# A change to a kernel

A Trainium2 kernel in Tile for eight cores. Each change is traced through the code before it is run; then its result is given, and at the end why.

## The inputs

From the reference program:

~~~python
D_MODEL = 1024
BATCH = 1
SEQ = 512
DEPTH = 2
DEC_BATCH = 1
DEC_SEQ = 256
PAST_LEN = 128
N_META = 16
BLOCK = 128
WINDOW = 128
N_HEADS = 8
N_KV_HEADS = 2
GQA_GROUP = N_HEADS // N_KV_HEADS
HEAD_DIM = 64
Q_DIM = N_HEADS * HEAD_DIM
KV_DIM = N_KV_HEADS * HEAD_DIM
POOL_DIM = D_MODEL // 2
POOL_WINDOWS = (2, 4, 8, 16)
N_POOL_GROUPS = len(POOL_WINDOWS)
POOL_GROUP = POOL_DIM // N_POOL_GROUPS
IN_DIM = Q_DIM + 2 * KV_DIM + POOL_DIM
MIX_DIM = Q_DIM + POOL_DIM
N_FOURIER_GROUPS = 4
FOURIER_GROUP = D_MODEL // N_FOURIER_GROUPS
D_FF = 2816
N_EVEN = (DEPTH + 1) // 2
N_ODD = DEPTH // 2
EPS = 1e-6
NEG_INF = -1e30
kernel_name = "hybrid_bidir_swa_pool_fnet_encoder"
_drawn_inputs = setup_float32
def setup_float32(seed: int = 0) -> dict:
    key = jax.random.key(0)
    ks = jax.random.split(key, 20)
    f32 = jnp.float32
    def nrm(k, shape, scale):
        return jax.random.normal(k, shape, f32) * scale
    def gain(k, shape):
        return 1.0 + 0.02 * jax.random.normal(k, shape, f32)
    return {
        "x_prompt": nrm(ks[0], (BATCH, SEQ, D_MODEL), 1.0),
        "x_sample": nrm(ks[1], (DEC_BATCH, DEC_SEQ, D_MODEL), 1.0),
        "meta_tokens": nrm(ks[2], (N_META, D_MODEL), 1.0),
        "norm_ffn1": gain(ks[3], (DEPTH, D_MODEL)),
        "ffn1_w_gate": nrm(ks[4], (DEPTH, D_MODEL, D_FF), D_MODEL ** -0.5),
        "ffn1_w_up": nrm(ks[5], (DEPTH, D_MODEL, D_FF), D_MODEL ** -0.5),
        "ffn1_w_down": nrm(ks[6], (DEPTH, D_FF, D_MODEL), D_FF ** -0.5),
        "norm_mix": gain(ks[7], (DEPTH, D_MODEL)),
        "w_in_ap": nrm(ks[8], (N_EVEN, D_MODEL, IN_DIM), D_MODEL ** -0.5),
        "attn_sink": nrm(ks[9], (N_EVEN, N_HEADS), 0.5),
        "pool_w": nrm(ks[10], (N_EVEN, N_POOL_GROUPS, POOL_GROUP, POOL_GROUP), POOL_GROUP ** -0.5),
        "pool_scale": gain(ks[11], (N_EVEN, POOL_DIM)),
        "w_out_ap": nrm(ks[12], (N_EVEN, MIX_DIM, D_MODEL), MIX_DIM ** -0.5),
        "w_out_fourier": nrm(ks[13], (N_ODD, D_MODEL, D_MODEL), D_MODEL ** -0.5),
        "norm_ffn2": gain(ks[14], (DEPTH, D_MODEL)),
        "ffn2_w_gate": nrm(ks[15], (DEPTH, D_MODEL, D_FF), D_MODEL ** -0.5),
        "ffn2_w_up": nrm(ks[16], (DEPTH, D_MODEL, D_FF), D_MODEL ** -0.5),
        "ffn2_w_down": nrm(ks[17], (DEPTH, D_FF, D_MODEL), D_FF ** -0.5),
        "norm_final": gain(ks[18], (D_MODEL,)),
    }
def setup_float32(seed=0):
    import zlib
    import numpy as np
    out = dict(_drawn_inputs(seed))
    spreads = {}
    factors = {'norm_ffn1': 5.222,
     'norm_mix': 3.657,
     'attn_sink': 60.352,
     'pool_scale': 5.024,
     'norm_ffn2': 6.078,
     'norm_final': 8.391}
    for name, (base, spread) in spreads.items():
        noise = np.random.default_rng([zlib.crc32(name.encode()), seed]).standard_normal(out[name].shape)
        drawn = base * np.exp(spread * noise) if base else spread * noise
        out[name] = __import__('jax').numpy.asarray(drawn.astype(out[name].dtype))
    for name, factor in factors.items():
        out[name] = (out[name] * factor).astype(out[name].dtype)
    return out
def setup_inputs():
    return {k: jnp.asarray(v).astype(jnp.bfloat16) for k, v in setup_float32(0).items()}
~~~

## The kernel

This version passes the check below. Parts that the changes do not touch are left out, as marked.

~~~python
import math
import ml_dtypes
import numpy as np
# ... lines 4 to 9 stand in the diff
AF = mybir.ActivationFunctionType
ALU = mybir.AluOpType
ALL = ("core_a", "core_b", "hbm")
GROUPS = [list(range(8))]
EPS = 1e-6
D = 1024
FF = 352
MT = [(0, 128), (128, 128), (256, 96)]
CH = [
    dict(name="P1", seq=0, pos=0, T=256, tiles=[(0, 128), (128, 128)]),
    dict(name="P2", seq=0, pos=256, T=272, tiles=[(0, 128), (128, 128), (256, 16)]),
    dict(name="S", seq=1, pos=0, T=272, tiles=[(0, 128), (128, 128), (256, 16)]),
]
SEQS = [528, 272]
SEQ_TILES = [[(128 * i, min(128, L - 128 * i)) for i in range((L + 127) // 128)] for L in SEQS]
def input_shard_spec():
    return {
        "x_prompt": (None, None, ALL),
        "ffn1_w_gate": (None, None, ALL),
        "ffn1_w_up": (None, None, ALL),
        "ffn1_w_down": (None, ALL, None),
        "ffn2_w_gate": (None, None, ALL),
        "ffn2_w_up": (None, None, ALL),
        "ffn2_w_down": (None, ALL, None),
        "norm_mix": (None, ALL),
        "norm_ffn2": (None, ALL),
        "norm_final": (ALL,),
        "attn_sink": (None, ALL),
        "w_out_ap": (None, None, ALL),
        "w_out_fourier": (None, None, ALL),
    }
def _bf(a):
    return np.ascontiguousarray(np.asarray(a, dtype=np.float64).astype(np.float32).astype(ml_dtypes.bfloat16))
def _dft(n, rows, cols, scale, fn):
    k = (np.outer(rows, cols) % n).astype(np.float64)
    return fn(2 * np.pi * k / n) * scale
def _consts():
    c = {}
    c["ident"] = _bf(np.eye(128))
    p = np.arange(128)[:, None]
    col = np.arange(384)[None, :]
    dist = np.abs(p + 128 - col)
    c["pdist"] = _bf(np.where(dist <= 128, dist.astype(np.float64), 1e36))
    c["slopes"] = np.ascontiguousarray(np.tile((2.0 ** -(np.arange(8) + 1.0))[:, None, None], (1, 128, 1)).astype(np.float32))
    fr = np.arange(256)
    cf = _dft(256, fr, fr, 1.0 / 16.0, np.cos).reshape(2, 128, 256)
    sf = _dft(256, fr, fr, 1.0 / 16.0, np.sin).reshape(2, 128, 256)
    half_cs = np.stack([cf, sf]).transpose(2, 0, 1, 3)[:, :, :, :128].reshape(128, 512)
    dsel = np.zeros((128, 2, 4, 4))
# ... lines 59 to 71 left out
    nt = sum(len(x) for x in SEQ_TILES)
# ... lines 73 to 90 left out
def kernel(tc, ins, outs):
# ... lines 92 to 94 left out
    def pool(name, bufs, psum=False):
        cm = tc.psum_pool(name=name, bufs=bufs) if psum else tc.sbuf_pool(name=name, bufs=bufs)
        pools.append(cm)
        return cm.__enter__()
    P = pool("persist", 1)
# ... lines 100 to 107 left out
    def load(name, shape, dt, src, eng=None, tag=None):
        t = P.tile(shape, dt, name=name, tag=tag, bufs=3) if tag else P.tile(shape, dt, name=name)
        dma(t[:], src, eng)
        return t
    def x_rows(ch, off, n):
        src = ins["x_sample"]
        a = ch["pos"] + off
        parts = []
        if a < 16:
            parts.append((0, 16 - a, ins["meta_tokens"][a:16, :]))
            parts.append((16 - a, n - (16 - a), src[0, 0 : a + n - 16, :]))
        else:
            parts.append((0, n, src[0, a - 16 : a - 16 + n, :]))
        return parts
    xt = {}
    def load_x(ci):
        for ti, (o, n) in enumerate(CH[ci]["tiles"]):
            t = X.tile([128, D], BF, name="xt", tag="xt", bufs=6)
            for p0, pn, src in x_rows(CH[ci], o, n):
                dma(t[p0 : p0 + pn, :], src)
            xt[ci, ti] = t
    wg, wu, wd = {}, {}, {}
    def load_w(f, l, which):
        k = (f, l)
        if which == "g":
            wg[k] = load("wg%d%d" % k, [128, 8, FF], BF, ins["ffn%d_w_gate" % f][l].rearrange("(k p) f -> p k f", p=128), tag="wg")
        elif which == "u":
            wu[k] = load("wu%d%d" % k, [128, 8, FF], BF, ins["ffn%d_w_up" % f][l].rearrange("(k p) f -> p k f", p=128), tag="wu")
        else:
            t = P.tile([128, 3, D], BF, name="wd%d%d" % k, tag="wd", bufs=3)
            src = ins["ffn%d_w_down" % f][l]
            dma(t[:, 0:2, :], src[0:256, :].rearrange("(k p) f -> p k f", p=128))
            dma(t[0:96, 2, :], src[256:352, :])
# ... lines 141 to 148 left out
    G_MIX, G_F2, G_FIN, G_PS = [8, 9], [10, 11], 12, 13
    load_x(2)
    dma(ident[:], cst["ident"][:, :], nc.scalar)
    dma(grow[:], ins["norm_ffn1"][0].rearrange("(k p) -> k p", p=128), nc.scalar)
# ... lines 153 to 158 left out
    xp = ins["x_prompt"][0]
# ... lines 160 to 164 left out
    dma(xs[0][0:16, 0, :], ins["meta_tokens"][:, bass.ds(pid_s * 128, 128)])
    load_w(1, 0, "d")
    nc.gpsimd.dma_start(out=growb[0:2, :], in_=ins["norm_mix"][:, :])
    nc.gpsimd.dma_start(out=growb[2:4, :], in_=ins["norm_ffn2"][:, :])
    nc.gpsimd.dma_start(out=growb[4:5, :], in_=ins["norm_final"][:].rearrange("(o p) -> o p", o=1))
    nc.gpsimd.dma_start(out=growb[5:9, :], in_=ins["pool_scale"][0].rearrange("(g p) -> g p", p=128))
# ... lines 171 to 175 left out
    hb = [P.tile([128, 8, c["T"] + 4], BF, name="hb" + c["name"]) for c in CH]
# ... lines 177 to 191 left out
    def merge(old):
        new = bg[:]
        del bg[:]
        while old or new:
            if old:
                bg.append(old.pop(0))
            if new:
                bg.append(new.pop(0))
# ... lines 200 to 220 left out
    def finish_stats(ci):
        owner.append(ci)
        r = W.tile([128, 3], F32, name="rt", tag="rt%d" % ci, bufs=2)
        rh = W.tile([128, 3], BF, name="rh", tag="rh%d" % ci, bufs=2)
        rtok[ci] = (r, rh)
        bg.extend(rsqrt_steps(vt[ci], [rh, r]))
    def seed_stats(ci, src):
        bg.append(lambda: nc.vector.tensor_scalar(vt[ci][:], src[:], 1.0 / D, EPS, op0=ALU.mult, op1=ALU.add))
# ... lines 229 to 241 left out
    for t in sst:
        nc.vector.memset(t[:], 0.0)
    def pro_square(ci, ti):
        n = CH[ci]["tiles"][ti][1]
        x = xt[ci, ti]
        junk = W2.tile([128, D], BF, name="junk", tag="junk")
        if ti == 0:
            nc.vector.tensor_tensor_reduce(junk[:n, :], x[:n, :], x[:n, :], 1.0, 0.0, ALU.mult, ALU.add, sst[ci][:n, ti : ti + 1])
        else:
            nc.scalar.activation(junk[:n, :], x[:n, :], AF.Square, accum_out=sst[ci][:n, ti : ti + 1])
    def pro_stats(ci):
        seed_stats(ci, sst[ci])
        finish_stats(ci)
    def pro_transpose(ci, ti):
        o, n = CH[ci]["tiles"][ti]
        x = xt[ci, ti]
        ps = PD.tile([128, 8, 128], BF, name="pst", tag="pd")
        ps2 = PG.tile([128, 8, 128], BF, name="pst2", tag="u") if ti == 1 else ps
        for k in range(8):
            nc.tensor.transpose((ps if k < 4 else ps2)[:, k, :n], x[:n, 128 * k : 128 * k + 128], ident[:n, :n])
        return ps, ps2
    def pro_evac(ci, ti, ps, k0=0, k1=8):
        o, n = CH[ci]["tiles"][ti]
        if k0 > 0 or k1 == 8:
            nc.vector.tensor_tensor(hb[ci][:, k0:k1, o : o + n], ps[:, k0:k1, :n], gcol0[:, k0:k1].unsqueeze(2).broadcast_to([128, k1 - k0, n]), op=ALU.mult)
            drip()
        else:
            for k in range(k0, k1):
                nc.scalar.activation(hb[ci][:, k, o : o + n], ps[:, k, :n], AF.Copy, scale=gcol0[:, k : k + 1])
    def pro_all(ci):
        nt = len(CH[ci]["tiles"])
        pss = [pro_transpose(ci, t) for t in range(nt)]
        pro_evac(ci, 1, pss[1][0], 0, 4)
        pro_evac(ci, 0, pss[0][0])
        if nt == 3:
            pro_evac(ci, 2, pss[2][0])
        pro_evac(ci, 1, pss[1][1], 4, 8)
    def pro_resid(ci):
        ch = CH[ci]
        ps2 = PM.tile([128, 512], BF, name="pst2", tag="pm") if ci == 2 else PD.tile([128, 512], BF, name="pst2", tag="pd")
        for ti, (o, n) in enumerate(ch["tiles"]):
            src = xt[ci, ti][:n, bass.ds(pid_p * 128, 128)] if ci == 2 else xs[ci][:n, ti, :]
            nc.tensor.transpose(ps2[:, o : o + n], src, ident[:n, :n])
        nc.scalar.copy(h[ci][:], ps2[:, : ch["T"]])
    def exchange_rs(ci):
        with tc.collective(replica_groups=GROUPS, shared_outs=[recv[ci][:]], sems=1, stream="c%d" % ci) as cc:
            inc = cc.remote_dma_broadcast_einops(recv[ci][:], send[ci][:], remote_sem=cc.sems[0], rearrange="R p S f -> S p R f")
            cc.wait_inc(cc.sems[0], inc, acquire=[recv[ci][:]])
    def exchange_ag(ci):
# ... lines 291 to 296 stand in the diff
        sq = W.tile([128, 272], BF, name="sq", tag="sq")
        nc.scalar.activation(sq[:, :T], h[ci][:], AF.Square)
        if relieve[0]:
            nc.scalar.activation(own[ci][:, :T], h[ci][:], AF.Copy, scale=gain)
        else:
            nc.vector.tensor_scalar(own[ci][:, :T], h[ci][:], gain, None, op0=ALU.mult)
        return sq
    def token_sums(tl, sq, dst):
        ps = PM.tile([128, 4], F32, name="pss", tag="pm")
        nt = len(tl)
        n0 = tl[0][1]
        full = sum(1 for _, n in tl if n == n0)
        for i, (o, n) in enumerate(tl):
            nc.tensor.matmul(ps[:n, i : i + 1], sq[:, o : o + n], ones[:], start=True, stop=True)
        cp = nc.vector.tensor_copy
        cp(dst[:n0, 0:full], ps[:n0, :full])
        if full < nt:
            n = tl[-1][1]
            cp(dst[:n, full:nt], ps[:n, full:nt])
    def publish2(ci, sq, mirrored=False):
        T = CH[ci]["T"]
        if mirrored:
            tl = CH[ci]["tiles"]
            nt = len(tl)
            ps = PM.tile([128, 512], F32, name="pmir", tag="pm") if ci == 2 else PD.tile([128, 512], F32, name="pmir", tag="pd")
            nc.tensor.matmul(ps[:, :T], perm[:], own[ci][:, :T], start=True, stop=True)
            for i, (o, n) in enumerate(tl):
                nc.tensor.matmul(ps[:n, 288 + i : 289 + i], sq[:, o : o + n], ones[:], start=True, stop=True)
            nc.scalar.copy(own[ci][:, :T], ps[:, :T])
            nc.scalar.copy(own[ci][:, T : T + 2], ps[:, 288:290])
            if nt == 3:
                n = tl[2][1]
                nc.scalar.copy(own[ci][:n, T + 2 : T + 3], ps[:n, 290:291])
        else:
            token_sums(CH[ci]["tiles"], sq, own[ci][:, T : T + 4])
        exchange_ag(ci)
    def norm_stats(ci, mix=False):
        T = CH[ci]["T"]
        old = []
        if mix:
            old = bg[:]
            del bg[:]
        else:
            flush()
        sv = W.tile([128, 3], F32, name="nsv", tag="nsv%d" % ci, bufs=2)
        bg.append(lambda: nc.vector.tensor_reduce(sv[:], hb[ci][:, :, T : T + 3].rearrange("p r t -> p t r"), axis=mybir.AxisListType.X, op=ALU.add))
        seed_stats(ci, sv)
        finish_stats(ci)
        merge(old)
    def norm_bc(ci):
        ch = CH[ci]
        if ci in owner:
# ... lines 349 to 353 left out
        b = W.tile([128, 272], F32, name="rb", tag="rb%d" % ci, bufs=1)
# ... lines 355 to 357 left out
    def ffn(ci, f, l, tags={}, late=False, gfirst=False, hooks={}, dve_evac=(2, 5), tanh=False):
# ... lines 359 to 363 left out
        def hook(n):
            for fn in hooks.get(n, ()):
                fn()
        def gate(mi):
            m0, mn = MT[mi]
            pgs[mi] = pg = PG.tile([128, 512], F32, name="psg", tag="g")
            for k in range(8):
                if mi == 2 and k == 7:
                    hook("h2")
                nc.tensor.matmul(pg[:mn, :T], wg[key][:, k, m0 : m0 + mn], hb[ci][:, k, :T], start=k == 0, stop=k == 7)
        def up(mi):
            m0, mn = MT[mi]
            pus[mi] = pu = PG.tile([128, 512], F32, name="psu", tag="u")
            for k in range(8):
                nc.tensor.matmul(pu[:mn, :T], wu[key][:, k, m0 : m0 + mn], hb[ci][:, k, :T], start=k == 0, stop=k == 7)
# ... lines 379 to 463 left out
    def reduce_a(ci):
        T = CH[ci]["T"]
        a = W2.tile([128, 4, 272], BF, name="ra", tag="ra", bufs=1)
        nc.vector.tensor_tensor(a[:, :, :T], recv[ci][:, 0:4, :], recv[ci][:, 4:8, :], op=ALU.add)
        drip()
        b = W2.tile([128, 2, 272], BF, name="rb2", tag="rb2", bufs=1)
# ... lines 470 to 472 left out
    def reduce_steps(ci):
        T = CH[ci]["T"]
        st = {}
        def s0():
            st["a"] = a = W2.tile([128, 4, 272], BF, name="ra", tag="ra", bufs=1)
            nc.vector.tensor_tensor(a[:, :, :T], recv[ci][:, 0:4, :], recv[ci][:, 4:8, :], op=ALU.add)
            drip()
        def s1():
            st["b"] = b = W2.tile([128, 2, 272], BF, name="rb2", tag="rb2", bufs=1)
            nc.vector.tensor_tensor(b[:, :, :T], st["a"][:, 0:2, :T], st["a"][:, 2:4, :T], op=ALU.add)
            drip()
        def s2():
            st["c"] = c = W2.tile([128, 272], F32, name="rc", tag="rc", bufs=1)
            nc.vector.tensor_tensor(c[:, :T], st["b"][:, 0, :T], st["b"][:, 1, :T], op=ALU.add)
            drip()
        def s3():
            st["d"] = d = W2.tile([128, 272], F32, name="rd", tag="rd", bufs=1)
# ... lines 490 to 495 left out
    def reduce_b(ci, kind):
        T = CH[ci]["T"]
        b = half[ci]
        c = W2.tile([128, 272], F32, name="rc", tag="rc", bufs=1)
        nc.vector.tensor_tensor(c[:, :T], b[:, 0, :T], b[:, 1, :T], op=ALU.add)
        drip()
        if kind == "ffn":
            d = W2.tile([128, 272], F32, name="rd", tag="rd", bufs=1)
# ... lines 504 to 522 left out
    def load_in():
        wi = ins["w_in_ap"][0]
# ... lines 525 to 527 left out
    def load_mixer():
        gate_tile(w_o)
        wo = ins["w_out_ap"][0]
        dma(w_o[0:64, :, :], wo[0:512, :].rearrange("(r p) f -> p r f", p=64))
        dma(w_pg[:], wo[512:1024, :].rearrange("(g p) f -> p g f", p=128))
        dma(wpl[:], ins["pool_w"][0].rearrange("g c d -> c g d"))
        dma(negd[:], cst["pdist"][:, :])
        dma(slp1[:], cst["slopes"][bass.ds(pid_s, 1), :, :].rearrange("o p q -> (o p) q"))
        dma(grow1[:], ins["norm_ffn1"][1:2, bass.ds(pid_s * 128, 128)])
        dma(sinkb[:], ins["attn_sink"][0:1, 0:1].broadcast_to([128, 1]))
# ... lines 538 to 551 left out
    def prep_mixer2():
        for hf in range(2):
            pw = PD.tile([128, 4, 128], F32, name="pwc", tag="pd")
            for q in range(4):
                r = 4 * hf + q
                nc.tensor.matmul(pw[64:128, q, :], wplT[:, r // 2, 64 * (r % 2) : 64 * (r % 2) + 64], w_pg[:, r // 2, :], start=True, stop=True)
            nc.scalar.copy(w_o[64:128, 4 * hf : 4 * hf + 4, :], pw[64:128])
# ... lines 559 to 562 left out
    def in_proj(ci):
# ... lines 564 to 566 left out
        def qk():
            st["pq"] = pq = PD.tile([128, 512], F32, name="pqk", tag="pd")
            for k in range(8):
                nc.tensor.matmul(pq[:, :T], w_in[:, k, 0:128], hb[ci][:, k, :T], start=k == 0, stop=k == 7)
        def v(i, tag="pd"):
            o, n = ch["tiles"][i]
            st["v", i] = pv = (PD if tag == "pd" else PG).tile([128, 512], F32, name="pvu", tag=tag)
            for k in range(8):
                nc.tensor.matmul(pv[:n, :128], hb[ci][:, k, o : o + n], w_in[:, k, 128:256], start=k == 0, stop=k == 7)
# ... lines 576 to 585 left out
    class Attn:
# ... lines 587 to 615 left out
        def flip(self, tag="pm"):
# ... lines 617 to 623 left out
            nf = sum(1 for j in self.kts if SEQ_TILES[s][j][1] == 128)
# ... lines 625 to 629 left out
        def mix(self, tag="u"):
# ... lines 631 to 634 left out
            if i > 0:
                srcs.append((i - 1, 136, 0, min(8, qn)))
            if i + 1 < len(SEQ_TILES[s]):
                srcs.append((i + 1, 0, qn - 8, 8))
# ... lines 639 to 648 left out
    def mix_ag(ci):
        with tc.collective(replica_groups=GROUPS, shared_outs=[recv[ci][:]], sems=1, stream="c%d" % ci) as cc:
            inc = cc.remote_dma_broadcast_einops(recv[ci][:], mixT[ci][:], remote_sem=cc.sems[0], repeat="R p f -> S p R f")
            cc.wait_inc(cc.sems[0], inc, acquire=[recv[ci][:]])
    def out_proj(ci, tag="pd"):
# ... lines 654 to 671 left out
    def load_wf():
# ... lines 673 to 675 left out
        dma(wf[:], ins["w_out_fourier"][0].rearrange("(k p) f -> p k f", p=128))
# ... lines 677 to 696 left out
    def fold(ci):
        T = CH[ci]["T"]
        hv = hb[ci][:].rearrange("p (g b) t -> p g b t", b=2)
# ... lines 700 to 702 left out
    def fold_odd(ci):
        T = CH[ci]["T"]
        hv = hb[ci][:].rearrange("p (g b) t -> p g b t", b=2)
        nc.vector.tensor_tensor(hv[:, :, 0, :T], hv[:, :, 0, :T], hv[:, :, 1, :T], op=ALU.subtract)
        drip()
    def fourier1(ci):
# ... lines 709 to 711 left out
        if ci == 0:
            pfs = {}
            for i, (o, n) in enumerate(ch["tiles"]):
                pfs[i] = pf = PG.tile([128, 512], F32, name="pf1", tag="g" if i % 2 else "u")
                for g in range(4):
                    nc.tensor.matmul(pf[:n, 128:256], hb[ci][:, 2 * g, o : o + n], wcs[:, g, 128:256], start=g == 0, stop=g == 3)
                for g in range(4):
                    nc.tensor.matmul(pf[:n, :128], esum[:, g, o : o + n], wcs[:, g, :128], start=g == 0, stop=False)
        for i, (o, n) in enumerate(ch["tiles"]):
            if ci == 0:
                pf = pfs[i]
                nc.tensor.matmul(pf[:n, :128], gx[ci][:, o : o + n], wx[:], start=False, stop=True)
            else:
                pf = PG.tile([128, 512], F32, name="pf1", tag="g" if i % 2 else "u")
                for g in range(4):
                    nc.tensor.matmul(pf[:n, :128], esum[:, g, o : o + n], wcs[:, g, :128], start=g == 0, stop=False)
                nc.tensor.matmul(pf[:n, :128], gx[ci][:, o : o + n], wx[:], start=False, stop=True)
                for g in range(4):
                    nc.tensor.matmul(pf[:n, 128:256], hb[ci][:, 2 * g, o : o + n], wcs[:, g, 128:256], start=g == 0, stop=g == 3)
            nc.scalar.activation(ftok[s][(pos + o) // 128][:n, :], pf[:n, :256], AF.Copy, scale=rtok[ci][0][:n, i : i + 1])
    def fourier2(ci):
        part = fourier2_parts(ci, "pd")
        part(range(len(SEQ_TILES[CH[ci]["seq"]])), True)
    def fourier2_parts(ci, tag):
        ch = CH[ci]
        T, s, pos = ch["T"], ch["seq"], ch["pos"]
        st = {"first": True}
        def go(tiles, last):
            tiles = list(tiles)
            if st["first"]:
                st["pf"] = (PM if tag == "pm" else PD).tile([128, 512], F32, name="pf2", tag=tag)
            pf = st["pf"]
            for i in tiles:
                n = SEQ_TILES[s][i][1]
                for cs in range(2):
                    nc.tensor.matmul(pf[:, :T], ftok[s][i][:n, 128 * cs : 128 * cs + 128], dftl[s][:n, i, cs, pos : pos + T], start=st["first"], stop=last and i == tiles[-1] and cs == 1)
                    st["first"] = False
            if last:
                nc.vector.tensor_tensor(h[ci][:], h[ci][:], pf[:, :T], op=ALU.add)
        return go
    fins = [[(16, 128), (144, 112)], [(0, 91), (91, 91), (182, 90)], [(16, 128), (144, 128)]]
    finw = [260, 388, 276]
    fin = [P.tile([128, w], BF, name="fin%d" % i) for i, w in enumerate(finw)]
    finall = [hb[0], P.tile([128, 8, finw[1]], BF, name="fina1"), hb[2]]
    def fin_init():
        for ci in range(3):
            nc.gpsimd.memset(fin[ci][:], 0.0)
    def fin_pub(ci, sq):
        tl = fins[ci]
        nt = len(tl)
        pt = PD.tile([128, 512], BF, name="pft", tag="pd")
        for i, (o, n) in enumerate(tl):
            nc.tensor.transpose(pt[:n, 128 * i : 128 * i + 128], own[ci][:, o : o + n], ident[:])
        n0 = tl[0][1]
        full = sum(1 for _, n in tl if n == n0)
        nc.scalar.copy(fin[ci][:n0, : 128 * full], pt[:n0, : 128 * full])
        if full < nt:
# ... lines 769 to 780 stand in the diff
        nc.vector.memset(gfin[0:1, 0:1], 0.0)
        dma(gfin[:], ins["norm_final"][:].rearrange("(o p) -> o p", o=1).broadcast_to([128, 128]))
        nc.scalar.copy(identf[:], ident[:])
    epst = P.tile([128, 1], F32, name="epst")
    halves = [fins[0][0], fins[0][1]]
    FW = 130
    def flat(t, a, n, w):
        return t[:].rearrange("p a b -> p (a b)")[:, a : a + n * w].rearrange("p (a b) -> p a b", a=n)
# ... lines 789 to 795 stand in the diff
        T = CH[ci]["T"]
        c0 = halves[0][0]
        key = (f, l)
        act = W2.tile([128, 3, 272], BF, name="act", tag="act")
        pgs, pus, sg = {}, {}, {}
        def hook(n):
            for fn in hooks.get(n, ()):
                fn()
        def proj(w, mi, tag, d):
            m0, mn = MT[mi]
            d[mi] = p = PG.tile([128, 512], F32, name="psl", tag=tag)
            for k in range(8):
                nc.tensor.matmul(p[:mn, c0:T], w[key][:, k, m0 : m0 + mn], hb[ci][:, k, c0:T], start=k == 0, stop=k == 7)
        def et(mi):
            mn = MT[mi][1]
            s = W.tile([128, 272], F32, name="sg", tag="sg")
            t = W.tile([128, 272], F32, name="tg", tag="tg")
            nc.vector.tensor_tensor(t[:mn, c0:T], pgs[mi][:mn, c0:T], rbc[ci][:mn, c0:T], op=ALU.mult)
            drip()
            nc.scalar.activation(s[:mn, c0:T], t[:mn, c0:T], AF.Silu)
            sg[mi] = s
        def es(mi):
            mn = MT[mi][1]
            u = W.tile([128, 272], F32, name="sg2", tag="sg2")
            nc.vector.scalar_tensor_tensor(u[:mn, c0:T], in0=sg[mi][:mn, c0:T], scalar=0.5, in1=rbc[ci][:mn, c0:T], op0=ALU.mult, op1=ALU.mult)
            drip()
            sg[mi] = u
        def eu(mi):
            mn = MT[mi][1]
            nc.vector.tensor_tensor(act[:mn, mi, c0:T], pus[mi][:mn, c0:T], sg[mi][:mn, c0:T], op=ALU.mult)
            drip()
        def down(p, q, a, k0, k1):
            o, n = halves[a]
            for j in range(4):
                m = 4 * q + j
                for ki in range(k0, k1):
                    kn = MT[ki][1]
                    nc.tensor.matmul(p[:, j, :n], wd[key][:kn, ki, 128 * m : 128 * m + 128], act[:kn, ki, o : o + n], start=ki == 0 and j == 0, stop=ki == 2 and j == 3)
        def evac(p, q, a):
            n = halves[a][1]
            (nc.vector.tensor_copy if q else nc.scalar.copy)(hs[a][:, 4 * q : 4 * q + 4, :], p[:, :, :n])
        proj(wg, 0, "g", pgs)
        norm_bc(ci)
        hook("g0")
        proj(wu, 0, "u", pus)
        et(0)
        hook("x0")
        es(0)
        eu(0)
        proj(wg, 1, "g", pgs)
        hook("m0")
        proj(wu, 1, "u", pus)
        et(1)
        hook("u1")
        es(1)
        eu(1)
        hook("m1")
        proj(wg, 2, "g", pgs)
        et(2)
        hook("e2")
        es(2)
        hook("g2")
        proj(wu, 2, "u", pus)
        eu(2)
        hook("m2")
        pd = {(0, q): PD.tile([128, 4, 128], F32, name="pdl", tag="pd") for q in range(2)}
        down(pd[0, 0], 0, 0, 0, 2)
        down(pd[0, 1], 1, 0, 0, 2)
        hook("n0")
        for a in range(2):
            if a:
                pd[1, 0] = PD.tile([128, 4, 128], F32, name="pdl", tag="pd")
                pd[1, 1] = PG.tile([128, 4, 128], F32, name="pdl", tag="g")
            for q in range(2):
                down(pd[a, q], q, a, 0 if a else 2, 3)
                evac(pd[a, q], q, a)
            with tc.collective(replica_groups=GROUPS, shared_outs=[hr[a]], sems=1, stream="c%d" % (2 * a)) as cc:
                inc = cc.remote_dma_broadcast_einops(hr[a], hs[a], remote_sem=cc.sems[0], rearrange="R p S f -> S p R f")
                cc.wait_inc(cc.sems[0], inc, acquire=[hr[a]])
            hook("d%d" % a)
        for a in range(2):
            o, n = halves[a]
            ptl[a] = PG.tile([128, 512], F32, name="ptl", tag="u")
            nc.tensor.matmul(ptl[a][:n, :128], h[0][:, o : o + n], identf[:], start=True, stop=False)
    def fin_half(a):
        o, n = halves[a]
        pt = ptl[a]
        for r in range(8):
            nc.tensor.matmul(pt[:n, :128], hr[a][:, r, :], ident[:], start=False, stop=r == 7)
        j = W2.tile([128, D], BF, name="junk", tag="junk")
# ... lines 886 to 894 stand in the diff
            nc.vector.tensor_reduce(tl[a][0][:], ha[a][:, :, 128:129].rearrange("p r t -> p t r"), axis=mybir.AxisListType.X, op=ALU.add)
        for a in range(2):
            nc.scalar.activation(tl[a][2][:], tl[a][0][:], AF.Sqrt, bias=epst[:], scale=1.0 / D)
            nc.vector.reciprocal(tl[a][3][:], tl[a][2][:])
        for a in range(2):
            o, n = halves[a]
            r = tl[a][3]
            ot = X.tile([128, D], BF, name="ot", tag="xt", bufs=6)
            dst = ot[:n].rearrange("p (r f) -> p r f", r=8)
            src = ha[a][:n, :, 0:128]
            nc.scalar.activation(dst[:, 6:8], src[:, 6:8], AF.Copy, scale=r[:n])
            nc.vector.tensor_scalar(dst[:, 0:6], src[:, 0:6], r[:n], None, op0=ALU.mult)
            dma(outs[0][0, o - 16 : o - 16 + n, :], ot[:n])
    def fin_stats(ci, last=False):
        nt = len(fins[ci])
        n0 = fins[ci][0][1]
        r = W.tile([128, 3], F32, name="rf", tag="rf%d" % ci, bufs=1)
        sv = W.tile([128, 3], F32, name="fsv", tag="fsv%d" % ci, bufs=1)
        rtok[ci] = (r, None)
        flush()
        part = finall[ci][:n0, :, 128 * nt : 128 * nt + nt]
        bg.append(lambda: nc.vector.tensor_reduce(sv[:n0, :nt], part.rearrange("p r t -> p t r"), axis=mybir.AxisListType.X, op=ALU.add))
        if last:
            rt = W.tile([128, 3], F32, name="frt", tag="frt%d" % ci, bufs=1)
            bg.append(lambda: nc.scalar.activation(rt[:n0, :nt], sv[:n0, :nt], AF.Sqrt, bias=epst[:n0], scale=1.0 / D))
            bg.append(lambda: nc.vector.reciprocal(r[:n0, :nt], rt[:n0, :nt]))
        else:
            bg.append(lambda: nc.vector.tensor_scalar(vt[ci][:n0, :nt], sv[:n0, :nt], 1.0 / D, EPS, op0=ALU.mult, op1=ALU.add))
            bg.extend(rsqrt_steps(vt[ci], [r]))
    def fin_out(ci, engs, only=None):
        flush()
        for i, (o, n) in enumerate(fins[ci]):
            if only is not None and i != only:
                continue
            ot = X.tile([128, D], BF, name="ot", tag="xt", bufs=6)
            dst = ot[:n].rearrange("p (r f) -> p r f", r=8)
            src = finall[ci][:n, :, 128 * i : 128 * i + 128]
            sc = rtok[ci][0][:n, i : i + 1]
            if engs[i] == "v":
                nc.vector.tensor_scalar(dst, src, sc, None, op0=ALU.mult)
            elif engs[i] == "s":
                nc.scalar.activation(dst[:, 5:8], src[:, 5:8], AF.Copy, scale=sc)
                nc.vector.tensor_scalar(dst[:, 0:5], src[:, 0:5], sc, None, op0=ALU.mult)
            else:
                nc.scalar.activation(dst, src, AF.Copy, scale=sc)
            a0 = CH[ci]["pos"] + o - 16
            dma(outs[CH[ci]["seq"]][0, a0 : a0 + n, :], ot[:n])
    def pub(ci, kind, gain):
        st = {}
        def b():
            reduce_b(ci, "ffn" if kind in ("fin", "four") else kind)
        def c():
            st["sq"] = publish1(ci, gain)
        def d():
            publish2(ci, st["sq"], kind == "four")
        def e():
            fin_pub(ci, st["sq"])
        return (lambda: reduce_a(ci)), b, c, (e if kind == "fin" else d)
    def col(i):
        return gcol[:, i : i + 1]
    def later(f, l, q):
        def go():
            k = (f, l)
            d, t = {"g": (wg, "wg"), "u": (wu, "wu"), "d": (wd, "wd")}[q]
            w = 3 if q == "d" else 8
            tile_ = P.tile([128, w, D if q == "d" else FF], BF, name="%s%d%d" % (t, f, l), tag=t, bufs=3)
            nc.vector.memset(tile_[0:1, 0, 0:1], 0.0)
            if q == "d":
                nc.vector.memset(tile_[0:1, 2, 0:1], 0.0)
                src = ins["ffn%d_w_down" % f][l]
                dma(tile_[:, 0:2, :], src[0:256, :].rearrange("(k p) f -> p k f", p=128))
                dma(tile_[0:96, 2, :], src[256:352, :])
            else:
                src = ins["ffn%d_w_%s" % (f, "gate" if q == "g" else "up")][l]
                dma(tile_[:], src.rearrange("(k p) f -> p k f", p=128))
            d[k] = tile_
        return go
    def steady(prev, kind, gain, nxt, load=(), extra={}):
        hk = {}
        if prev is not None:
            a, b, c, d = pub(prev, kind, gain)
            hk = {"u1": [a] + list(load), "g2": [b], "m2": [c], "d1": [d]}
        if nxt is not None:
            hk["u0"] = [lambda: norm_stats(nxt)]
        for k, v in extra.items():
            hk[k] = hk.get(k, []) + v
        return hk
    def table(fn):
        nc.scalar.activation(tiny[:, 1:2], tiny[:, 0:1], fn)
    def warm(n):
        ps = PM.tile([128, 512], F32, name="pwarm", tag="pm")
        for _ in range(n):
            nc.tensor.matmul(ps[:], zeros[:, 0:128], zeros[:], start=True, stop=True)
    A = [Attn(0, i) for i in range(5)] + [Attn(1, i) for i in range(3)]
    turn = {t: k for k, t in enumerate((5, 6, 7, 4, 3, 2, 1, 0))}
    def seq(*fns):
        def go():
            for f in fns:
                f()
        return go
    def S(t):
        return lambda: A[t].score(sbufs[turn[t] % 3])
    def K(t, tag="pd"):
        return lambda: A[t].score_pe(tag)
    def Z(t):
        return lambda: A[t].normalize()
    def F(t, tag="pm"):
        return lambda: A[t].flip(tag)
    def N(t):
        return seq(A[t].normalize, A[t].flip)
    def hot(n):
        def go():
            for _ in range(n):
                ps = PD.tile([128, 512], F32, name="phot", tag="pd")
                nc.tensor.matmul(ps[:], zeros[:, 0:128], zeros[:], start=True, stop=True)
        return go
    def M(t, tag="u"):
        return lambda: A[t].mix(tag)
    def U(t):
        return lambda: A[t].put()
    def NS(ci):
        return lambda: norm_stats(ci)
    def NB(ci):
        return lambda: norm_bc(ci)
    def MA(ci):
        return lambda: mix_ag(ci)
    def mixed(ci, first, gain):
        st = {}
        def c():
            st["sq"] = publish1(ci, gain)
        return (lambda: first(ci)), c, (lambda: publish2(ci, st["sq"]))
    def early(prev, kind, gain, extra={}, last="g2"):
        a, b, c, d = pub(prev, kind, gain)
        hk = {"u0": [a], "m0": [b], "u1": [c], last: [d]}
        for k, v in extra.items():
            hk[k] = hk.get(k, []) + v
        return hk
    def run():
# ... lines 1033 to 1038 stand in the diff
        pro_all(2)
        pro_square(2, 2)
        pro_stats(2)
        prep_gain0()
        warm(2)
        load_in()
        p = [mixed(ci, pro_resid, gcol0[:, 8:9]) for ci in range(2)]
        ffn(2, 1, 0, late=True, gfirst=True, hooks={
            "m0": [p[1][0]], "u1": [p[1][1]], "g2": [p[0][0]], "m2": [p[1][2], p[0][1]],
            "d0": [p[0][2], load_mixer], "d3": [lambda: pro_resid(2)],
            "d4": [NS(1)], "d5": [lambda: drip(2)], "d6": [lambda: drip(2)], "d7": [lambda: drip(2)]}, dve_evac=(1, 4, 6))
        a, b, c, d = pub(2, "ffn", col(G_MIX[0]))
        r0, r1, r2, r3, r4 = reduce_steps(2)
        ffn(1, 1, 0, tags={5: "g", 6: "u"}, late=True, hooks={
            "g0": [flush, prep_gains2],
            "u0": [r0], "m0": [r1], "u1": [NS(0), r2], "m1": [r3], "g2": [r4],
            "m2": [c, prep_mixer], "d0": [d], "end": [lambda: table(AF.Exp)],
            "d1": [prep_mixer1], "d2": [lambda: norm_stats(2, mix=True)], "d3": [lambda: drip(2)], "d4": [lambda: drip(2)], "d5": [lambda: drip(2)],
            "d6": [lambda: drip(2)], "d7": [lambda: drip(4)]})
        fin_init()
        ip = [in_proj(c) for c in range(3)]
        o, oc, od = zip(*[mixed(c, out_proj, col(G_F2[0])) for c in range(3)])
        a, b, c, d = pub(1, "ffn", col(G_MIX[0]))
        qk, v, ve, qke = ip[2]
        vs = [f for i in range(3) for f in (lambda i=i: v(i, "g" if i == 2 else "pd"), lambda i=i: ve(i))]
        relieve[0] = True
        ffn(0, 1, 0, tanh=True, dve_evac=(1, 4, 6), hooks={
            "g0": [prep_mixer2, qk, load_wf, later(2, 0, "g"), later(2, 0, "u"), later(2, 0, "d")], "u0": [a, NB(2), qke, vs[0], vs[1]], "m0": [b, vs[2], vs[3], vs[4], vs[5], K(5), S(5), K(6)],
            "u1": [S(6), c, K(7)], "m1": [Z(5), S(7)], "g2": [d, Z(6), Z(7)], "m2": [F(5, "g"), F(6), F(7, "pd")], "n1": [M(5), U(5)], "n2": [M(6), U(6)], "n3": [M(7, "g"), U(7), MA(2)],
            "d2": [NS(1), drip],
            "d3": [lambda: drip(2)], "d4": [lambda: drip(2)], "d5": [lambda: drip(2)], "d6": [lambda: drip(2)], "d7": [lambda: drip(2)]})
        a, b, c, d = pub(0, "ffn", col(G_MIX[0]))
        qk1, v1, ve1, qke1 = ip[1]
        qk0, v0, ve0, qke0 = ip[0]
        vs0 = [f for i in range(2) for f in (lambda i=i: v0(i), lambda i=i: ve0(i))]
        relieve[0] = False
        out_proj(2)
        oc[2]()
        qk1()
        od[2]()
        v1(0, "g")
        ve1(0)
        norm_bc(1)
        qke1()
        v1(1, "u")
        ve1(1)
        a()
        v1(2, "g")
        ve1(2)
        prep_fourier(0)
        K(4)()
        K(3)()
        norm_stats(2)
        b()
        c()
        ffn(2, 2, 0, late=True, tanh=True, dve_evac=(0, 1, 2, 5), hooks={
            "g0": [S(4), S(3)], "p1": [d, Z(4), Z(3)], "p2": [F(4, "pd")],
            "u0": [NS(0), lambda: drip(4), later(1, 1, "g"), later(1, 1, "u")],
            "u1": [M(4, "pd"), qk0, lambda: drip(2), lambda: v0(0, "g"), lambda: v0(1, "u"), NB(0), U(4), lambda: ve0(0), qke0, lambda: ve0(1)],
            "m1": [F(3, "pd")], "h2": [K(2), S(2), K(1), S(1)],
            "g2": [M(3, "pd"), U(3), K(0), Z(2), S(0)], "m2": [F(2), Z(1)], "n0": [Z(0)], "n2": [M(2, "g"), U(2), MA(1)],
            "n4": [F(1)], "d0": [F(0, "u")], "d2": [M(1, "pd"), U(1)], "d4": [M(0, "pd"), U(0), MA(0), lambda: out_proj(1, "g"), oc[1]], "d7": [od[1]]})
        prep_fourier(1)
        table(AF.Silu)
        out_proj(0)
        oc[0]()
        norm_stats(1)
        prep_mid()
        a, b, c, d = pub(2, "ffn", gcol1[:])
        r0, r1, r2, r3, r4 = reduce_steps(2)
        ffn(1, 2, 0, late=True, hooks={
# ... lines 1110 to 1116 stand in the diff
        ffn(0, 1, 1, tags={7: "g"}, hooks={
            "g0": [NS(2)], "u0": [lambda: fold(2), lambda: fold_odd(2)], "u1": [r0], "m1": [r1, lambda: fourier1(2), r2, r3, r4, c],
            "g2": [d], "m2": [f2[2], fc[2]], "d0": [lambda: fold(1)], "d1": [fd[2], NS(1)], "d6": [lambda: fold_odd(1)]})
        fourier1(1)
        norm_stats(2)
        flush()
        a, b, c, d = pub(0, "four", col(G_MIX[1]))
        halfp2 = fourier2_parts(1, "pm")
        ffn(2, 2, 1, tags={5: "g", 6: "u"}, late=True, dve_evac=(0, 1, 3, 5), hooks={
            "g0": [a, b, c, fin_init2], "p2": [d], "m1": [NS(0), drip, lambda: fold(0)], "g2": [lambda: drip(2)], "m2": [lambda: fold_odd(0), flush], "n2": [lambda: halfp2((2, 3, 4), False)],
            "d0": [lambda: fourier1(0)], "d3": [lambda: halfp2((0, 1), True), fc[1]], "d6": [fd[1]]})
        f2[0]()
        fc[0]()
        norm_stats(1)
        hot(2)()
        a, b, c, d = pub(2, "fin", col(G_FIN))
        r0, r1, r2, r3, r4 = reduce_steps(2)
        ffn(1, 2, 1, tags={5: "g", 6: "u"}, late=True, hooks={"g0": [fd[0]], "p1": [flush], "p2": [r0, r1], "u0": [r2], "u1": [r3], "m1": [NS(0)], "g2": [r4], "m2": [c], "d3": [d]})
        r0, r1, r2, r3, r4 = reduce_steps(1)
        a, b, c, e = pub(1, "fin", col(G_FIN))
        ffn_last(2, 1, {
            "g0": [lambda: fin_stats(2), drip], "x0": [lambda: drip(2)],
            "u1": [r0], "e2": [r1], "m2": [lambda: fin_out(2, "aa", 0), r2, r3], "d0": [r4, c], "d1": [e, lambda: table(AF.Sqrt)]})
        hot(2)()
        fin_half(0)
        fin_out(2, "vv", 1)
        fin_half(1)
        fin_stats(1, last=True)
        fin_out(1, "vva")
        out_halves()
    ET = mybir.EngineType
    with tc.manual_schedule(engines={ET.PE, ET.Activation, ET.DVE}):
        run()
    for cm in reversed(pools):
        cm.__exit__(None, None, None)
~~~

## The check

Each version is built for the chip and then run in the instruction-level simulator with its race detector on. The run must end, and the outputs must be finite and agree with the reference within bounds. A version can fail by a data race, a semaphore race, a deadlock, NaN or inf, wrong values, a read of memory that it has not written, or a refusal by the build. The simulator fills memory that was never written with NaN and refuses most reads of bytes that still belong to an earlier tile. Tile gives a tile its slot at its first write; tiles of one tag take their slots in the order in which the code first writes them, while other ready work may be reordered; a deadlock over slots is found when the kernel is built.

## Change 1, to the kernel above

~~~diff
--- before.py
+++ after.py
@@ -4,6 +4,7 @@
 import concourse.bass as bass
 import concourse.tile as tile
 from concourse import mybir
+from concourse.libnrt import PhysicalAddress, get_dma_mask_from_physical, logical_to_physical_core_id
 BF = mybir.dt.bfloat16
 F32 = mybir.dt.float32
 I32 = mybir.dt.int32
@@ -291,6 +292,18 @@
         with tc.collective(replica_groups=GROUPS, shared_outs=[hb[ci][:]], sems=1, stream="c%d" % ci) as cc:
             inc = cc.remote_dma_broadcast_einops(hb[ci][:], own[ci][:], remote_sem=cc.sems[0], repeat="R p f -> S p R f")
             cc.wait_inc(cc.sems[0], inc, acquire=[hb[ci][:]])
+    def gather0(dst, src, stream):
+        with tc.collective(replica_groups=GROUPS, shared_outs=[dst], sems=2, stream=stream) as cc:
+            passed = cc.remote_sem_update_broadcast(cc.sems[1]).ins
+            for arm in tc.SwitchCoreId([mybir.EngineType.Pool], n=256):
+                rank = arm.logical % 8
+                phys = [logical_to_physical_core_id(arm.logical - rank + r, arm.node_id_4, trn_type="TRN2") for r in range(8)]
+                masks = [get_dma_mask_from_physical(p, phys[0]) for p in phys]
+                pa = PhysicalAddress.from_phys(phys[0], node_id=arm.node_id_4)
+                cc.remote_dma(dst[:, rank, :], src, remote_sem=cc.sems[0], pid=pa.pnc, routing_id=pa.rid, dma_engine_mask=masks[rank])
+                if rank == 0:
+                    cc.wait_inc(cc.sems[0], sum(bin(m).count("1") for m in masks), acquire=[dst])
+            cc.wait_inc(cc.sems[1], passed.remote_sem_inc(), acquire=[dst])
     relieve = [False]
     def publish1(ci, gain):
         T = CH[ci]["T"]
@@ -769,12 +782,20 @@
             n = tl[-1][1]
             nc.scalar.copy(fin[ci][:n, 128 * full : 128 * nt], pt[:n, 128 * full : 128 * nt])
         token_sums(tl, sq, fin[ci][:, 128 * nt : 128 * nt + 4])
+        if ci == 1:
+            gather0(finall[ci][:n0], fin[ci][:n0], "c1")
+            return
         with tc.collective(replica_groups=GROUPS, shared_outs=[finall[ci][:n0]], sems=1, stream="c%d" % ci) as cc:
             inc = cc.remote_dma_broadcast_einops(finall[ci][:n0], fin[ci][:n0], remote_sem=cc.sems[0], repeat="R p f -> S p R f")
             cc.wait_inc(cc.sems[0], inc, acquire=[finall[ci][:n0]])
     identf = P.tile([128, 128], F32, name="identf")
     gfin = P.tile([128, 128], BF, name="gfin")
     facc = P.tile([128, 2], F32, name="facc")
+    def fin_init1():
+        hz = P.tile([128, 8, FF], BF, name="hz", tag="wg", bufs=3)
+        for a in range(2):
+            ha.append(flat(hz, 8 * FW * a, 8, FW))
+            nc.vector.memset(ha[a], 0.0)
     def fin_init2():
         nc.vector.memset(facc[:], 0.0)
         nc.vector.memset(epst[:], EPS)
@@ -789,7 +810,7 @@
     hs = [flat(send[0], 0, 8, 128), flat(send[0], 1024, 8, 112)]
     hr = [flat(recv[0], 0, 8, 128), flat(recv[0], 1024, 8, 112)]
     hf = [fin[0][:, 0:FW], fin[0][:, FW : 2 * FW]]
-    ha = [flat(hb[0], 0, 8, FW), flat(hb[0], 8 * FW, 8, FW)]
+    ha = []
     ptl = {}
     def ffn_last(f, l, hooks):
         ci = 0
@@ -886,9 +907,7 @@
         nc.scalar.activation(j[:n, :128], pt[:n, :128], AF.Square, accum_out=facc[:n, a : a + 1])
         nc.vector.tensor_tensor(hf[a][:n, 0:128], pt[:n, :128], gfin[:n, :], op=ALU.mult)
         nc.vector.tensor_copy(hf[a][:, 128:129], facc[:, a : a + 1])
-        with tc.collective(replica_groups=GROUPS, shared_outs=[ha[a]], sems=1, stream="f%d" % a) as cc:
-            inc = cc.remote_dma_broadcast_einops(ha[a], hf[a], remote_sem=cc.sems[0], repeat="R p f -> S p R f")
-            cc.wait_inc(cc.sems[0], inc, acquire=[ha[a]])
+        gather0(ha[a], hf[a], "f%d" % a)
     def out_halves():
         tl = [[W.tile([128, 1], F32, name="hv%d" % q, tag="hv%d%d" % (q, a), bufs=1) for q in range(4)] for a in range(2)]
         for a in range(2):
@@ -1033,6 +1052,7 @@
         warm(7)
         for c in range(3):
             nc.gpsimd.memset(own[c][:], 0.0)
+        nc.gpsimd.memset(finall[1][:], 0.0)
         pro_square(2, 0)
         pro_square(2, 1)
         prep_gains()
@@ -1110,7 +1130,7 @@
             "g0": [od[0], lambda: drip(9)], "p1": [r0, r1], "u0": [r2, later(1, 1, "d"), later(2, 1, "g")], "u1": [r3], "m1": [NS(0)], "g2": [r4], "m2": [c], "d1": [d]})
         ffn(0, 2, 0, tags={5: "g", 6: "u"}, hooks=steady(1, "ffn", gcol1[:], 2, extra={"g0": [lambda: load_dft(1), lambda: load_dft(0)]}))
         ffn(2, 1, 1, tags={5: "g", 6: "u"}, hooks=steady(0, "ffn", gcol1[:], 1, load=[later(2, 1, "u")]))
-        ffn(1, 1, 1, tags={5: "g", 6: "u"}, hooks=steady(2, "four", col(G_MIX[1]), 0, load=[later(2, 1, "d")]))
+        ffn(1, 1, 1, tags={5: "g", 6: "u"}, hooks=steady(2, "four", col(G_MIX[1]), 0, load=[later(2, 1, "d")], extra={"d4": [fin_init1]}))
         f2, fc, fd = zip(*[mixed(c, fourier2, col(G_F2[1])) for c in range(3)])
         a, b, c, d = pub(1, "four", col(G_MIX[1]))
         r0, r1, r2, r3, r4 = reduce_steps(1)
~~~

### Trace

1. The diff, hunk by hunk.
 - Import: three helpers from `concourse.libnrt`.
 - `gather0(dst, src, stream)`: new collective with `sems=2`, a semaphore broadcast, a Pool-side switch over core ids, one `remote_dma` per core into `dst[:, rank, :]` at `phys[0]`, and two waits.
 - `fin_pub`: for `ci == 1` the broadcast becomes `gather0` on `finall[1][:91]` from `fin[1][:91]`, stream "c1".
 - `fin_init1`: tile `hz` [128, 8, 352] BF, tag "wg"; two views appended to `ha`, each memset to 0 on DVE.
 - `ha`: no longer views of `hb[0]`, starts empty.
 - `fin_half`: broadcast becomes `gather0(ha[a], hf[a], "f%d" % a)`.
 - `run`: Pool memset of `finall[1]`; `fin_init1` in hook "d4" of `ffn(1, 1, 1)`.

2. Shapes in `gather0`. For `ci == 1`, `fins[1] = [(0, 91), (91, 91), (182, 90)]`, so `n0 = 91`, `full = 2`, `nt = 3`. `dst` is [91, 8, 388], `dst[:, rank, :]` is [91, 388], and `src` is `fin[1][:91]`, [91, 388]. For the halves, `ha[a]` is [128, 8, 130], its slice [128, 130], and `hf[a]` is [128, 130] cut from `fin[0]` of width 260. They match for rank 0, a middle rank 4 and rank 7. The partitions come from dim 0, as the Trainium skill's page "SBUF — State Buffer" demands. Operands are SBUF only, so DMA is legal.

3. Are the source bytes written? `fin_init` zeroes all of `fin[0..2]`, so row 90 of the third tile in `fin[1]`, column 387 and column 129 of each `hf[a]` hold finite values. `fin_half` writes columns 0:128 and 128 before the call. No unwritten source byte.

4. Where does data land? All eight cores address `phys[0]`, the physical core of rank 0 in the group, because `arm.logical - rank + r` with r = 0 is the group's first core. With logical 5, rank is 5, the list is cores 0 to 7, and the slice is `dst[:, 5, :]`. Core 0 therefore collects all eight rows; cores 1 to 7 receive nothing. Question: what do cores 1 to 7 then read in `fin_stats(1, last=True)`, `fin_out(1, "vva")` and `out_halves`?
 For `finall[1]`: `nc.gpsimd.memset(finall[1][:], 0.0)` at the start of `run` covers all 128 partitions and 3104 elements. For `ha`: `nc.vector.memset(ha[a], 0.0)` covers both views. Their sums are 0; `Sqrt` gets 0/D with bias `epst` = 1e-6, about 1e-3; the reciprocal is about 1000; times 0 is 0. No NaN. Had `ha` stayed on `hb[0]`, column 128 would hold old signed data and a negative sum could reach `Sqrt`; the move removes that.

5. Consequence for the outputs: on cores 1 to 7 the rows of `outs[0]` from `fin_out(1, ...)` and `out_halves` become zero. Whether this counts depends on which core's output is compared. `input_shard_spec` names inputs only, and in the old code all eight cores wrote the same complete output, so one copy suffices. The printed lines do not settle it. The zero fills show a layout in which the other cores need only be finite. This stays open as risk.

6. Semaphores on core 0. The wait is `sum(bin(m).count("1") for m in masks)`. Each sender r passes `dma_engine_mask=masks[r]`, with the mask from core r to `phys[0]`, and the receiver sums the same function over the same list. If each engine in a mask posts one increment, which fits the Trainium skill's page "DMA: Bandwidth & Descriptors" (each participating engine posts a strongly ordered +1 after its data), the full sum means all eight transfers have landed. Could a partial mixture satisfy it? Only the total does, and likely no later collective reuses this `sems[0]`: after the "c1" gather only "f0" and "f1" follow. How `remote_dma` counts inside the builder is not printed.

7. `sems[1]`: every core broadcasts once and every core waits `passed.remote_sem_inc()`. Cores 1 to 7 get no data, so without this they would have no evidence that peers had passed the entry of the collective. All eight cores issue the broadcast before the switch and wait after it, so it always fills. Core 0 blocks in its arm on `sems[0]` only after its own broadcast and its own send: `cc.remote_dma` precedes `if rank == 0`. No cycle among cores: all run "c1", then "f0", "f1" from the same program.

8. Peers write into core 0's memory. Could one write land before core 0's memset or its old tile's reads? `shared_outs=[dst]` names the buffer, and a collective sends ready signals for which its peers wait; the memset of `ha` at "d4" of `ffn(1, 1, 1)` and that of `finall[1]` are earlier writers of `dst`, so the ready signal depends on them. Earlier code relied on the same argument names for `recv` and `hb`, but the closing line is `shared_outs=[dst]` on every core, core 0 included. After arrival, `acquire=[dst]` orders core 0's reads behind the wait.

9. Slot of `hz`. Printed writers of tag "wg": `wg10`, `wg20` (in `ffn(0, 1, 0)`), `wg11` (in `ffn(2, 2, 0)`), `wg21` (in `ffn(1, 2, 0)`), then `hz`. With three slots, `wg21` follows `wg10`, whose last reader is `ffn(0, 1, 0)`. `hz` follows `wg20`, whose last reader is `ffn(0, 2, 0)`. That call precedes `ffn(2, 1, 1)` and `ffn(1, 1, 1)`, so the DVE memset waits only on PE work already queued. No deadlock. `wg11` and `wg21` keep the other two slots until their last use. Nothing later takes tag "wg". Size: 2 × 8 × 130 = 2080 elements of the tile's 2816, so the views fit, do not overlap, and space does not grow.

10. Is `ha` filled before its first use? `fin_half` and `out_halves` read `ha[a]` when called, after `ffn_last`; `fin_init1` appended both entries in `ffn(1, 1, 1)`. The hook "d4" is called in other `ffn` calls, and `ffn(0, 1, 1)`, also without `late`, uses "d6"; the d loop itself is left out. `steady` merges `extra` by `hk.get(k, []) + v`, so the entry is added.

11. Neighbours. The `finall[1]` memset on Pool touches SBUF only. The new DVE memset sits under the manual schedule between `ffn` evacuations and depends on nothing later. The removed broadcast's wait went with it; both replacement waits stand in `gather0`. `fin_pub` returns after the gather, so no double send. `ci == 2` keeps its broadcast.

12. Weighing. No data race, slot cycle, unwritten read or shape fault was found. The riskiest new access is the cross-core write into `ha`, closed by `shared_outs=[dst]` together with the `sems[0]` wait on core 0. Remaining risks: outputs of cores 1 to 7 being compared (wrong values), and unseen builder behaviour of `SwitchCoreId` and `remote_dma`. The forecast is a pass, with the zero outputs on seven cores as the main reservation.

Verdict before the run: it passes the check (chance of passing: 70 in 100).

### Result

The version passed the check.

## Why change 1 passed

A near version read memory that it had not written, or went out of bounds:

~~~text
concourse.bass_interp.WorkerFailure: Worker process crashed during simulation: 2 (exit code 1), 3 (exit code 1), 4 (exit code 1), 5 (exit code 1), 6 (exit code 1)
Worker 2 raised RuntimeError: Attempt to read data for sbuf tensor fina1_235 (id: 96) accessed memory that's uninitialized
(The other workers' errors are in this exception's `raised`, and on stderr.)
~~~

From that version to this one:

~~~diff
--- before.py
+++ after.py
@@ -792,4 +792,9 @@
     gfin = P.tile([128, 128], BF, name="gfin")
     facc = P.tile([128, 2], F32, name="facc")
+    def fin_init1():
+        hz = P.tile([128, 8, FF], BF, name="hz", tag="wg", bufs=3)
+        for a in range(2):
+            ha.append(flat(hz, 8 * FW * a, 8, FW))
+            nc.vector.memset(ha[a], 0.0)
     def fin_init2():
         nc.vector.memset(facc[:], 0.0)
@@ -806,5 +811,5 @@
     hr = [flat(recv[0], 0, 8, 128), flat(recv[0], 1024, 8, 112)]
     hf = [fin[0][:, 0:FW], fin[0][:, FW : 2 * FW]]
-    ha = [flat(hb[0], 0, 8, FW), flat(hb[0], 8 * FW, 8, FW)]
+    ha = []
     ptl = {}
     def ffn_last(f, l, hooks):
@@ -1048,4 +1053,5 @@
         for c in range(3):
             nc.gpsimd.memset(own[c][:], 0.0)
+        nc.gpsimd.memset(finall[1][:], 0.0)
         pro_square(2, 0)
         pro_square(2, 1)
@@ -1125,5 +1131,5 @@
         ffn(0, 2, 0, tags={5: "g", 6: "u"}, hooks=steady(1, "ffn", gcol1[:], 2, extra={"g0": [lambda: load_dft(1), lambda: load_dft(0)]}))
         ffn(2, 1, 1, tags={5: "g", 6: "u"}, hooks=steady(0, "ffn", gcol1[:], 1, load=[later(2, 1, "u")]))
-        ffn(1, 1, 1, tags={5: "g", 6: "u"}, hooks=steady(2, "four", col(G_MIX[1]), 0, load=[later(2, 1, "d")]))
+        ffn(1, 1, 1, tags={5: "g", 6: "u"}, hooks=steady(2, "four", col(G_MIX[1]), 0, load=[later(2, 1, "d")], extra={"d4": [fin_init1]}))
         f2, fc, fd = zip(*[mixed(c, fourier2, col(G_F2[1])) for c in range(3)])
         a, b, c, d = pub(1, "four", col(G_MIX[1]))
~~~

In `gather0` every core pushes to `phys[0]`, so core 0 alone receives `dst[:, rank, :]`, eight rows of it. Yet all eight cores run `fin_stats(1, last=True)`, `fin_out(1, "vva")` and `out_halves`. The easiest break was therefore cores 1 to 7 reading `finall[1]`, a tile no data ever reaches there. `nc.gpsimd.memset(finall[1][:], 0.0)` writes it first: the sums are 0, `Sqrt` sees the bias 1e-6, and the outputs are finite zeros.

The near version lacks that line. It also lacks `fin_init1` and keeps `ha` on `hb[0]`, but the message does not concern `ha`. The error shown, worker 2's, names `fina1`, the name of `finall[1]`, as uninitialized. The crashed workers listed are 2 to 6; if workers are numbered as the cores are, core 0 is not among them. The message does not name the reading instruction; likely it is the `tensor_reduce` in `fin_stats`, the first printed reader. The deciding rule, from the check and the message, is that most reads need an earlier write of that core's own copy, whether by the core itself or by a peer. In the passing kernel before the change, the `repeat=` broadcast delivered every row to every core.

On core 0, reads of `dst` wait through `acquire=[dst]`. `wait_inc` itself holds no engine, and the join pads the other arms to rank 0's total. That zero rows of `outs[0]` on seven cores are accepted follows from the pass; the comparison itself is not printed.

On a chip. No chip run of this version is shown, and a pass in the simulator leaves that open.

The trace in hindsight. The forecast was right. Step 4 decided it: only core 0 receives, and the memset of `finall[1]` covers the other seven.

Step 7 is false in "Core 0 blocks in its arm on `sems[0]`": `wait_inc` here executes nothing and holds no engine; later accesses of `dst` wait.

Step 9 lists `wg10` among "Printed writers", but its load stands in left-out lines. Step 6 rested on a guess about how `remote_dma` counts per engine, and step 10 on the left-out d loop. Step 5's doubt is settled for this check: zero rows on cores 1 to 7 do not fail it.

To carry over. When a broadcast becomes a gather to one core while all cores keep running the readers, check on every non-receiving core who writes the destination before its first read.
